# A change to a kernel

A Trainium2 kernel in Tile. Each change is traced through the code before it is run; then its result is given, and at the end why.

## The inputs

From the reference program:

~~~python
D_MODEL = 1024
BATCH = 1
SEQ = 512
DEPTH = 2
DEC_BATCH = 1
DEC_SEQ = 256
PAST_LEN = 128
GRID_W = 64
BLOCK = 128
HEAD_DIM = 64
MIX_WIDTH = D_MODEL
EPS = 1e-6
ROPE_THETA = 10000.0
A_HEADS = 4
A_KV = 2
WINDOW = 128
B_HEADS = 4
B_Q_RANK = 256
B_KV_RANK = 128
B_NOPE = 64
B_ROPE = 32
B_V = 64
C_HEADS = 4
C_KV = 2
D_HEADS = 4
D_QK = 32
D_V = 64
N_ALIBI = A_HEADS + D_HEADS
D_FF = 2816
CONV_W = 3
IN_SIZES = (
    A_HEADS * HEAD_DIM, A_KV * HEAD_DIM, A_KV * HEAD_DIM,
    B_Q_RANK, B_KV_RANK, B_ROPE,
    C_HEADS * HEAD_DIM, C_KV * HEAD_DIM, C_KV * HEAD_DIM,
    D_HEADS * 2 * D_QK, D_HEADS * 2 * D_QK, D_HEADS * D_V,
)
IN_WIDTH = sum(IN_SIZES)
kernel_name = "hybrid_parallel_heads_encoder"
_drawn_inputs = setup_inputs
def setup_inputs(seed: int = 0) -> dict:
    key = jax.random.key(seed)
    ks = jax.random.split(key, 24)
    f32 = jnp.float32
    L = DEPTH
    def nrm(k, shape, scale):
        return jax.random.normal(k, shape, f32) * scale
    def gain(k, shape):
        return 1.0 + 0.05 * jax.random.normal(k, shape, f32)
    return {
        "x_prompt": nrm(ks[0], (BATCH, SEQ, D_MODEL), 1.0),
        "x_sample": nrm(ks[1], (DEC_BATCH, DEC_SEQ, D_MODEL), 1.0),
        "g_attn": gain(ks[2], (L, D_MODEL)),
        "w_in": nrm(ks[3], (L, D_MODEL, IN_WIDTH), D_MODEL ** -0.5),
        "a_sink": nrm(ks[4], (L, A_HEADS), 0.5),
        "b_q_norm": gain(ks[5], (L, B_Q_RANK)),
        "b_w_q_up": nrm(ks[6], (L, B_Q_RANK, B_HEADS * (B_NOPE + B_ROPE)), B_Q_RANK ** -0.5),
        "b_kv_norm": gain(ks[7], (L, B_KV_RANK)),
        "b_w_kv_up": nrm(ks[8], (L, B_KV_RANK, B_HEADS * (B_NOPE + B_V)), B_KV_RANK ** -0.5),
        "c_q_norm": gain(ks[9], (L, HEAD_DIM)),
        "c_k_norm": gain(ks[10], (L, HEAD_DIM)),
        "d_lambda_q1": nrm(ks[11], (L, D_QK), 0.1),
        "d_lambda_k1": nrm(ks[12], (L, D_QK), 0.1),
        "d_lambda_q2": nrm(ks[13], (L, D_QK), 0.1),
        "d_lambda_k2": nrm(ks[14], (L, D_QK), 0.1),
        "d_sub_norm": gain(ks[15], (L, D_V)),
        "w_out": nrm(ks[16], (L, MIX_WIDTH, D_MODEL), MIX_WIDTH ** -0.5),
        "g_ffn": gain(ks[17], (L, D_MODEL)),
        "w_up": nrm(ks[18], (L, D_MODEL, 2 * D_FF), D_MODEL ** -0.5),
        "b_up": nrm(ks[19], (L, 2 * D_FF), 0.02),
        "conv_w": nrm(ks[20], (L, CONV_W, 2 * D_FF), CONV_W ** -0.5),
        "conv_b": nrm(ks[21], (L, 2 * D_FF), 0.02),
        "w_down": nrm(ks[22], (L, D_FF, D_MODEL), D_FF ** -0.5),
        "g_final": gain(ks[23], (D_MODEL,)),
    }
def setup_inputs(seed=0):
    import zlib
    import numpy as np
    out = dict(_drawn_inputs(seed))
    spreads = {}
    factors = {'a_sink': 6.299,
     'b_q_norm': 8.0,
     'b_kv_norm': 7.535,
     'c_q_norm': 8.0,
     'c_k_norm': 8.0,
     'd_lambda_k2': 3.559,
     'b_up': 2.81,
     'conv_b': 2.74}
    for name, (base, spread) in spreads.items():
        noise = np.random.default_rng([zlib.crc32(name.encode()), seed]).standard_normal(out[name].shape)
        drawn = base * np.exp(spread * noise) if base else spread * noise
        out[name] = jnp.asarray(drawn.astype(out[name].dtype))
    for name, factor in factors.items():
        out[name] = (out[name] * factor).astype(out[name].dtype)
    return out
~~~

## The kernel

This version passes the check below. Parts that the changes do not touch are left out, as marked.

~~~python
import math
from contextlib import ExitStack
import numpy as np
import concourse.bass as bass
from concourse import mybir
from concourse._compat import with_exitstack
F32 = mybir.dt.float32
F32R = mybir.dt.float32r
AF = mybir.ActivationFunctionType
ALU = mybir.AluOpType
AX = mybir.AxisListType
PSUM = bass.MemoryType.PSUM
DRAM = bass.MemoryType.DRAM
P = 128
L = 2
KT = 8
TP, TS = 512, 256
T = TP + TS
NT = T // P
SEQ = ((0, TP), (TP, TS))
FT = 22
EPS = 1e-6
NEG = -1.0e30
CHUNKS = ((0, 8), (8, 15), (15, 22))
TILES = {
    "bckv": 768, "bcq0": 512, "bcq1": 640, "ak": 256, "aq0": 0, "aq1": 128,
    "ck": 1184, "cq0": 928, "cq1": 1056, "dk0": 1696, "dq0": 1440, "dk1": 1824, "dq1": 1568,
}
TNAMES = list(TILES)
G_ATTN, G_FFN, BQN, BKVN, CQN, CKN, DSUB, SINK, LAM, BUP, CONVW, CONVB = (
    0, 8, 16, 18, 19, 20, 21, 22, 26, 154, 198, 330)
NPAR = 374
C_ID, C_BLK, C_ONE, C_DQS, C_AT, C_DT, C_KC, C_KS = 0, 128, 130, 131, 133, 517, 1413, 1541
NCON = 1669
WO_PARTS = ((6, 7), (0, 1, 4, 5, 2, 3))
WO_AT = [sum(len(q) for q in WO_PARTS[:i]) for i in range(len(WO_PARTS))]
RING, TMP_BUFS, P_BUFS, PT_BUFS, GH_BUFS = 32, 3, 9, 2, 9
MQ, W_BUFS = 0, 4
LAST_M = 4
WARM = 18
WSPLIT = 512
HOLD, HOLD_Y = 6, 3
ENG = {"xl": "pdd", "wl": "p", "ul": "ppd", "ssA": "p", "ssB": "ppd", "ssC": "ppd", "ssD": "p", "rot": "p",
       "rot2": "d", "cq": "d", "bl": "dpp", "ql": "p", "olD": "p", "ol": "pdd", "olz": "pd", "acc": "ddp",
       "rbc": "d", "pl": "d", "cmb": "d"}
WHOLD, DHOLD = (1, 3), (6, 7)
PLAN = """
dk0.s dq0.s dk1.s dk0.p dq0.p dq1.p dq1.s vd.0 1D0p vd.s ropec 1D0s 1D1p vd.1 1D1s 2D0p 2D0s
dk1.p 1D2p 2D1p 1D2s vac.s vac.0 ak.s 2D1s 1D3p ak.p aq0.p cv6.s 2D2p 2D2s 1A0p vac.1 aq0.s 1D3s
2D3p 1A0s 1A1p 1A1s aq1.p ck.s aq1.s cq0.s 1A2p 2A0p 1A2s 2A0s cq0.p 2A1p 2D3s 1A3s 1A3p ck.p
2A2p 2A3s cq1.p 1C0p 2A2s latkv.p 2C0p 1C0s cv0.p 2A1s cq1.s 1C1p latkv.s latq.s 2C0s 2A3p
latq.p vb.0 ropeb cv7.p 1C1s 2C1p vb.1 ropek ropeq.s vb.s ropeq.p 1C3s 2C1s 1C2p pq0.s cv1.s
pq0.p cv0.s 1C3p 2C3p pk0.p pq1.s cv1.p pk0.s 1C2s cv6.p 1B0p reload 1B0s pk1.s 2C2p 2C2s 1B1p
2B0p pq1.p cv4.s pk1.p cv7.s 1B1s w03.p w01.s w03.s w02.s 2C3s w05.s w07.s 1B2s w06.p 1B2p cv5.s
w07.p 1B3s w00.p 2B1p 2B0s 2B1s w00.s 2B2s 2B3s 1B3p cv2.s cv3.s w06.s 2B2p 2B3p w04.p w04.s
w02.p cv5.p cv3.p w05.p cv2.p w01.p cv4.p
"""
@with_exitstack
def encoder(ctx: ExitStack, tc, a, y):
    nc = tc.nc
    mq = nc.scalar if MQ else nc.sync
    act, dve, pool, pe = nc.scalar, nc.vector, nc.gpsimd, nc.tensor
    cp = ctx.enter_context(tc.tile_pool(name="cp", bufs=1))
    rp = ctx.enter_context(tc.tile_pool(name="rp", bufs=RING))
    wp = ctx.enter_context(tc.tile_pool(name="wp", bufs=W_BUFS))
    pp = ctx.enter_context(tc.tile_pool(name="pp", bufs=2))
    ps = ctx.enter_context(tc.tile_pool(name="ps", bufs=1, space=PSUM))
    dp = ctx.enter_context(tc.tile_pool(name="dp", bufs=1, space=DRAM))
    con = cp.tile([P, NCON], F32, name="con")
    ident = con[:, C_ID:C_ID + P]
    mhalf = cp.tile([P, 12], F32, name="mhalf")
    pool.memset(mhalf, -0.5)
    def bank(tag, bufs):
        return ps.tile([P, 512], F32, tag=tag, bufs=bufs, name=tag)
    def b_mm():
        return bank("mm", 2)
    def b_sc():
        return bank("sc", 2)
    def b_pt():
        return bank("pt", 2)
    def b_o():
        return bank("o", 1)
    def b_r():
        return bank("r", 1)
    def slot(nm, dtype=F32R):
        return rp.tile([P, T], dtype, tag="t", name=nm)
    def tmp(nm="tmp"):
        return pp.tile([P, T], F32, tag="tmp", bufs=TMP_BUFS, name=nm)
    def behind(later, earlier):
        tc.add_manual_dep(later.ins, earlier.ins.name,
                          mybir.DependencyInfo(mybir.DependencyClass.NoSync, mybir.DependencyReason.DATA),
                          reason="issue order")
    lane = {}
    def queue(*ins):
        for i in ins:
            e = i.ins.engine
            if e in lane:
                behind(i, lane[e])
            lane[e] = i
    turn = {}
    def eng(nm):
        i = turn[nm] = turn.get(nm, -1) + 1
        return {"d": dve, "p": pool, "a": act}[ENG[nm][i % len(ENG[nm])]]
    def lo(eng, out, src, hi):
        return eng.tensor_tensor(out, src, hi.bitcast(F32), op=ALU.subtract)
    def load_weights(src, n):
        raw = wp.tile([P, 1024], F32, tag="wraw", bufs=2, name="wraw")
        nc.sync.dma_start(out=raw[:, :n], in_=src)
        return raw
    def weights(src, n):
        raw = load_weights(src, n)
        h = wp.tile([P, 1024], F32R, tag="wh", name="wh")
        l = wp.tile([P, 1024], F32R, tag="wl", name="wl")
        act.activation(h[:, :n], raw[:, :n], AF.Copy)
        for c in range(0, n, WSPLIT):
            sl = slice(c, min(c + WSPLIT, n))
            lo(eng("wl"), l[:, sl], raw[:, sl], h[:, sl])
        return h, l
    def small_weights(src, n):
        raw = wp.tile([P, 1024], F32, tag="wraw", bufs=2, name="uraw")
        nc.sync.dma_start(out=raw[:, :n], in_=src)
        h = wp.tile([P, 256], F32R, tag="uh", bufs=2, name="uh")
        l = wp.tile([P, 256], F32R, tag="ul", bufs=2, name="ul")
        act.activation(h[:, :n], raw[:, :n], AF.Copy)
        lo(eng("ul"), l[:, :n], raw[:, :n], h[:, :n])
        return h, l
    def move(out, in_):
        mq.dma_start(out=out.bitcast(F32), in_=in_.bitcast(F32))
    def acc3(out, terms):
        first = None
        for i, ((ah, al), (bh, bl)) in enumerate(terms):
            m = pe.matmul(out, ah, bh, start=i == 0, stop=False)
            first = first or m
            pe.matmul(out, ah, bl, start=False, stop=False)
            pe.matmul(out, al, bh, start=False, stop=i == len(terms) - 1)
        return first
    def rstd(sqs, n, ncol, dim, banks=None):
        nt = n // P
        b1, b2 = banks or (b_r, b_r)
        s = b1()
        rhs = con[:, C_ONE:C_ONE + 1] if ncol == 1 else con[:, C_BLK:C_BLK + 2]
        for t in range(nt):
            for i, sq in enumerate(sqs):
                m1 = pe.matmul(s[:, t * ncol:(t + 1) * ncol], sq[:, t * P:(t + 1) * P], rhs,
                               start=i == 0, stop=i == len(sqs) - 1)
        out = spread(s, n, ncol, dim, b2)
        marks.insert(0, m1)
        return out
    def spread(s, n, ncol, dim, b2):
        nt = n // P
        r = pp.tile([P, 8], F32, tag="rst", bufs=4, name="rst")
        m = nt * ncol
        m3 = dve.tensor_scalar(r[:, :m], s[:, :m], 1.0 / dim, EPS, op0=ALU.mult, op1=ALU.add)
        pool.tensor_tensor(r[:, :m], r[:, :m], mhalf[:, :m], op=ALU.pow)
        out = b2()
        if ncol > 1:
            w = tmp("rbc")
            wide = w[:, :n].rearrange("p (c d) -> p c d", c=m)
            src = r[:, :m].unsqueeze(2).to_broadcast([P, m, P // ncol])
            e = eng("rbc")
            if e is act:
                act.activation(wide, src, AF.Copy)
            else:
                e.tensor_copy(wide, src)
        for t in range(nt):
            src = w[:, t * P:(t + 1) * P] if ncol > 1 else r[:, t:t + 1].to_broadcast([P, P])
            m2 = pe.transpose(out[:, t * P:(t + 1) * P], src, ident)
        marks[:] = [m2, m3]
        return out
    marks = []
    sums = {}
    normed = []
    def xsquare(x, k, si):
        off, n = SEQ[si]
        sl = slice(off, off + n)
        if "acc" not in sums:
            sums["acc"] = pp.tile([P, T], F32, tag="acc", bufs=1, name="acc")
        acc = sums["acc"]
        if si not in sums:
            sums[si] = [acc[:, sl]]
            act.activation(acc[:, sl], x[k][:, sl], AF.Square)
        else:
            sq = pp.tile([P, TP], F32, tag="ot", bufs=3, name="sq")
            act.activation(sq[:, :n], x[k][:, sl], AF.Square)
            i = eng("acc").tensor_tensor(acc[:, sl], acc[:, sl], sq[:, :n], op=ALU.add)
            if si == 0 and normed and k >= normed[0]:
                behind(i, normed[1])
    def xstat(si):
        r = rstd(sums.pop(si), SEQ[si][1], 1, KT * P, (b_r, b_sc))
        if not (0 in sums or 1 in sums):
            sums.clear()
            normed.clear()
        return r
    def xnorm(x, si, g, xh, xl, r=None, hold=None):
        off, n = SEQ[si]
        sl = slice(off, off + n)
        r = r or xstat(si)
        for k in range(KT):
            t = tmp("xt") if xh else slot("y", F32)
            i = dve.scalar_tensor_tensor(t[:, :n], x[k][:, sl], g[:, k:k + 1], r[:, :n], op0=ALU.mult, op1=ALU.mult)
            if hold and k >= hold[0]:
                behind(i, hold[1])
            if xh is None:
                nc.sync.dma_start(out=y[:, k * T + off:k * T + off + n], in_=t[:, :n])
            else:
                act.activation(xh[k][:, sl], t[:, :n], AF.Copy)
                lo(eng("xl"), xl[k][:, sl], t[:, :n], xh[k][:, sl])
        if si == 1:
            normed[:] = [HOLD, i]
    def pair_tiles(nm):
        h = [slot(f"{nm}h{k}") for k in range(KT)]
        l = [slot(f"{nm}l{k}") for k in range(KT)]
        return h, l
    def attention(l, x, par, sm, xin, loads, ready):
        lam_init = 0.8 - 0.6 * math.exp(-0.3 * l)
        def small(nm, n):
            return pp.tile([P, n], F32, tag=nm, bufs=1, name=nm)
        xh, xl = xin if xin else pair_tiles("x")
        g = par[:, G_ATTN:G_ATTN + KT]
        wcache = {}
        def wt(nm):
            if nm not in wcache:
                wcache[nm] = weights(a["w_in"][l, TNAMES.index(nm)], 1024)
            return wcache[nm]
        def proj(nm, si):
            h, lw = wt(nm)
            off, n = SEQ[si]
            out = b_mm()
            acc3(out[:, :n], [((h[:, k * P:(k + 1) * P], lw[:, k * P:(k + 1) * P]),
                               (xh[k][:, off:off + n], xl[k][:, off:off + n])) for k in range(KT)])
            return out
        def nat_weights(src, w):
            parts = []
            for k0, k1 in ((0, 3), (3, 6), (6, 8)) if w > 256 else ((0, 4), (4, 8)):
                parts.append((k0, weights(src[:, k0 * w:k1 * w], (k1 - k0) * w)))
            def at(k):
                k0, (h, lw) = [q for q in parts if q[0] <= k][-1]
                c = (k - k0) * w
                return h[:, c:c + w], lw[:, c:c + w]
            return at
        def nat(at, w, t):
            out = b_mm()
            sl = slice(t * P, (t + 1) * P)
            acc3(out[:, :w], [((xh[k][:, sl], xl[k][:, sl]), at(k)) for k in range(KT)])
            return out
        def v_split(vs, t, src):
            for i, v in enumerate(vs):
                s = src[:, 128 * i:128 * i + 128].rearrange("p (h d) -> p h d", h=2)
                act.activation(v[:, t, :, 0:64], s, AF.Copy)
                dve.tensor_tensor(v[:, t, :, 64:128], s, v[:, t, :, 0:64].bitcast(F32), op=ALU.subtract)
        def new_v1(nm):
            return [sm.tile([P, NT, 2, P], F32R, tag="v", bufs=4, name=nm)]
        def new_v(nm):
            return new_v1(nm + "0") + new_v1(nm + "1")
        def p_tile():
            return sm.tile([P, 512], F32, tag="p", bufs=P_BUFS, name="p")
        def stat(nm):
            return pp.tile([P, 4], F32, tag=nm, bufs=6, name=nm)
        def scale_rows(nm, t, r):
            e = eng(nm)
            if e is act:
                act.activation(t, t, AF.Copy, scale=r)
            else:
                e.tensor_scalar(t, t, r, 1.0, op0=ALU.mult, op1=ALU.mult)
        def turned(pt, w):
            ph = sm.tile([P, 512], F32R, tag="ph", bufs=PT_BUFS, name="ph")
            pl = sm.tile([P, 512], F32R, tag="pl", bufs=PT_BUFS, name="pl")
            act.activation(ph[:, :w], pt[:, :w], AF.Copy)
            if eng("pl") is dve:
                lo(dve, pl[:, :w], pt[:, :w], ph[:, :w])
            else:
                act.activation(pl[:, :w].bitcast(F32), pt[:, :w], AF.Copy)
                lo(pool, pl[:, :w], pl[:, :w].bitcast(F32), ph[:, :w])
            return ph, pl
        def pv(vt, hv, j, dst, si, probs):
# ... lines 276 to 307 left out
            ot = pp.tile([P, TP], F32, tag="ot", bufs=3, name="ot")
# ... lines 309 to 311 left out
        def score(out, mms, q0, k0, n):
            for i, (q, k) in enumerate(mms):
                pe.matmul(out, q[:, q0:q0 + P], k[:, k0:k0 + n], start=i == 0, stop=i == len(mms) - 1)
        def plain(nm, mms, si):
# ... lines 316 to 341 left out
            return probs
        def biased(jobs, escale, sink=None):
            mx, nm, s = stat("mx"), stat("nm"), stat("s")
            m = len(jobs)
# ... lines 346 to 359 left out
        def out_tile(m):
            if m not in o32:
                o32[m] = slot(f"o{m}", F32)
            return o32[m]
        a_q, a_k = {}, {}
        def halves(j):
            return slice(64 * j, 64 * j + 64), slice(64 - 64 * j, 128 - 64 * j)
        def dup_k(dst, j):
            r, q = halves(j)
            for t in dst:
                move(t[q, :], t[r, :])
        def a_proj_q(t, si, src):
            off, n = SEQ[si]
            sl = slice(off, off + n)
            for j in range(2):
                h = 2 * t + j
                if h not in a_q:
                    a_q[h] = slot(f"aq{h}")
                r, q = halves(j)
                scale = 0.125 * 2.0 ** (h + 1)
                act.activation(a_q[h][r, sl], src[r, :n], AF.Copy, scale=scale)
                dve.scalar_tensor_tensor(a_q[h][q, sl], src[r, :n], scale, a_q[h][r, sl].bitcast(F32),
                                         op0=ALU.mult, op1=ALU.subtract)
        def split_k(store, nm, si, src):
            off, n = SEQ[si]
            for j in range(2):
                first = j not in store
                if first:
                    store[j] = (slot(f"{nm}h{j}"), slot(f"{nm}l{j}"))
                r, _ = halves(j)
                kh, kl = store[j]
                act.activation(kh[r, off:off + n], src[r, :n], AF.Copy)
                lo(dve, kl[r, off:off + n], src[r, :n], kh[r, off:off + n])
                if not first:
                    dup_k((kh, kl), j)
        def gqa_mms(q, k):
            return [(q, part) for part in k]
        class AHead:
            def __init__(self, h):
                self.h = h
                self.probs = {}
            def prepare(self):
                pass
# ... lines 403 to 424 left out
            def second(self, si):
                h = self.h
                pv(v_a[0], h // 2, h % 2, out_tile(h // 2), si, self.probs[si])
        c_q, c_k = {}, {}
        rope = {}
        def load_rope(nm):
            t = sm.tile([P, 2, TP], F32, tag="rope", bufs=1, name="rope" + nm)
            nc.sync.dma_start(out=t, in_=a["rope_" + nm].rearrange("p (c t) -> p c t", c=2))
            rope[nm] = t
        SWAP = [(i + 16) % 32 for i in range(32)]
        def rotate(t, tab, n):
            u = tmp("rot")
            dve.stream_shuffle(u[:, :n], t[:, :n], SWAP)
            eng("rot").tensor_tensor(t[:, :n], t[:, :n], tab[:, 0, :n], op=ALU.mult)
            eng("rot2").tensor_tensor(u[:, :n], u[:, :n], tab[:, 1, :n], op=ALU.mult)
            dve.tensor_tensor(t[:, :n], t[:, :n], u[:, :n], op=ALU.add)
        def c_prep(src, n, gain):
            sq, t = tmp("csq"), tmp("ct")
            act.activation(sq[:, :n], src[:, :n], AF.Square)
            act.activation(t[:, :n], src[:, :n], AF.Copy, scale=gain)
            r = rstd([sq], n, 2, 64)
            rotate(t, rope["c"], n)
            dve.tensor_tensor(t[:, :n], t[:, :n], r[:, :n], op=ALU.mult)
            return t
        def c_proj_q(t, si, src):
            off, n = SEQ[si]
            z = c_prep(src, n, gcq)
            for j in range(2):
                h = 2 * t + j
                if h not in c_q:
                    c_q[h] = slot(f"cq{h}")
                r, q = halves(j)
                act.activation(c_q[h][r, off:off + n], z[r, :n], AF.Copy)
                lo(eng("cq"), c_q[h][q, off:off + n], z[r, :n], c_q[h][r, off:off + n])
        def c_proj_k(si, src):
            split_k(c_k, "ck", si, c_prep(src, SEQ[si][1], par[:, CKN:CKN + 1]))
        class CHead:
            def __init__(self, h):
                self.h = h
                self.probs = {}
            def prepare(self):
                pass
            def first(self, si):
                self.probs[si] = plain("ssC", gqa_mms(c_q[self.h], c_k[self.h // 2]), si)
            def second(self, si):
                h = self.h
                pv(v_c[0], h // 2, h % 2, out_tile(4 + h // 2), si, self.probs[si])
        BSC = 96.0 ** -0.5
        b_lat, b_st = {}, {}
        def b_norm(names, srcs, gain, si):
            off, n = SEQ[si]
            sqs, ts = [], []
            for i, src in enumerate(srcs):
                sq, t = tmp("bsq"), tmp("bt")
                act.activation(sq[:, :n], src[:, :n], AF.Square)
                act.activation(t[:, :n], src[:, :n], AF.Copy, scale=gain[:, i:i + 1])
                sqs.append(sq)
                ts.append(t)
            r = rstd(sqs, n, 1, P * len(srcs))
            for nm, t in zip(names, ts):
                if nm not in b_lat:
                    b_lat[nm] = (slot(nm + "h"), slot(nm + "l"))
                h, lw = b_lat[nm]
                dve.tensor_tensor(t[:, :n], t[:, :n], r[:, :n], op=ALU.mult)
                act.activation(h[:, off:off + n], t[:, :n], AF.Copy)
                lo(eng("bl"), lw[:, off:off + n], t[:, :n], h[:, off:off + n])
        def up(w, names, si):
            off, n = SEQ[si]
            out = b_mm()
            wh, wl = w
            terms = []
            for i, nm in enumerate(names):
                h, lw = b_lat[nm]
                c = slice(i * P, (i + 1) * P)
                terms.append(((wh[:, c], wl[:, c]), (h[:, off:off + n], lw[:, off:off + n])))
            acc3(out[:, :n], terms)
            return out
        def up_q(t):
            return small_weights(a["w_qup"][l, t], 256)
        def b_rope_q(si):
            if "q" not in bst:
                bst["q"] = (slot("qrh"), slot("qrl"))
                bst["qw"] = up_q(2)
            qh, ql = bst["q"]
            off, n = SEQ[si]
            src = up(bst["qw"], ("q0", "q1"), si)
            t = tmp("qr")
            act.activation(t[:, :n], src[:, :n], AF.Copy, scale=BSC)
            rotate(t, rope["b"], n)
            act.activation(qh[:, off:off + n], t[:, :n], AF.Copy)
            lo(eng("ql"), ql[:, off:off + n], t[:, :n], qh[:, off:off + n])
        def b_rope_k(kr):
            u = pp.tile([P, NT, 32], F32, tag="kru", bufs=1, name="kru")
            kc = con[:, C_KC:C_KC + 128].rearrange("p (t d) -> p t d", t=4)
            ks = con[:, C_KS:C_KS + 128].rearrange("p (t d) -> p t d", t=4)
            for t0, t1 in ((0, 4), (4, 6)):
                m = t1 - t0
                dve.tensor_tensor(u[:, t0:t1, 0:16], kr[:, t0:t1, 16:32], ks[:, :m, 0:16], op=ALU.mult)
                dve.tensor_tensor(u[:, t0:t1, 16:32], kr[:, t0:t1, 0:16], ks[:, :m, 16:32], op=ALU.mult)
                dve.tensor_tensor(kr[:, t0:t1, :], kr[:, t0:t1, :], kc[:, :m, :], op=ALU.mult)
            dve.tensor_tensor(kr, kr, u, op=ALU.add)
            out = slot("krs")
            for si, (off, n) in enumerate(SEQ):
                pt = b_r()
                for t in range(n // P):
                    pe.transpose(pt[:32, t * P:(t + 1) * P], kr[:, off // P + t, :], ident)
                act.activation(out[0:32, off:off + n], pt[:32, :n], AF.Copy)
                lo(dve, out[32:64, off:off + n], pt[:32, :n], out[0:32, off:off + n])
            return out
        def b_pair(what, t, si):
            names, scale = (("kv",), 1.0) if what == "k" else (("q0", "q1"), BSC)
            first = (what, t) not in bst
            if first:
# ... lines 538 to 544 left out
            for j in range(2):
                hi, lw = b_st[what, 2 * t + j]
                r, _ = halves(j)
                act.activation(hi[0:64, sl], src[r, :n], AF.Copy, scale=scale)
                dve.scalar_tensor_tensor(lw[0:64, sl], src[r, :n], scale, hi[0:64, sl].bitcast(F32),
                                         op0=ALU.mult, op1=ALU.subtract)
            if first:
                return
            for j in range(2):
                h = 2 * t + j
                hi, lw = b_st[what, h]
                if what == "k":
                    move(hi[64:96, :], bst["k"][0:32, :])
                    move(lw[64:96, :], bst["k"][32:64, :])
                else:
                    move(hi[64:96, :], bst["q"][0][32 * h:32 * h + 32, :])
                    move(lw[64:96, :], bst["q"][1][32 * h:32 * h + 32, :])
        def b_values(w, t):
            out = b_mm()
            h, lw = b_lat["kv"]
            sl = slice(t * P, (t + 1) * P)
            acc3(out[:, :256], [((h[:, sl], lw[:, sl]), (w[0][:, :256], w[1][:, :256]))])
            v_split(v_b, t, out)
        class BHead:
            def __init__(self, h):
                self.h = h
                self.probs = {}
            def prepare(self):
                pass
            def first(self, si):
                (qh, ql), (kh, kl) = b_st["q", self.h], b_st["k", self.h]
                self.probs[si] = plain("ssB", [(qh[:96, :], kh[:96, :]), (qh[:96, :], kl[:96, :]), (ql[:96, :], kh[:96, :])],
                                       si)
            def second(self, si):
                h = self.h
                pv(v_b[h // 2], h % 2, h % 2, out_tile(2 + h // 2), si, self.probs[si])
        d_hl, d_st = {}, {}
        def d_parts(what, t):
            if (what, t) not in d_hl:
                d_hl[what, t] = (slot("dh"), slot("dl"))
            return d_hl[what, t]
        def d_stack(what, t):
            h, lw = d_hl[what, t]
            for j in range(4):
                st = d_st[what, 4 * t + j] = slot(f"d{what}{4 * t + j}")
                for i, part in enumerate((h, lw, h) if what == "q" else (h, h, lw)):
                    move(st[32 * i:32 * i + 32, :], part[32 * j:32 * j + 32, :])
        def d_proj(what, t, si, src):
            off, n = SEQ[si]
            sl = slice(off, off + n)
            first = (what, t) not in d_hl
            h, lw = d_parts(what, t)
            if what == "q":
                sc = con[:, C_DQS + t:C_DQS + t + 1]
                act.activation(h[:, sl], src[:, :n], AF.Copy, scale=sc)
                dve.scalar_tensor_tensor(lw[:, sl], src[:, :n], sc, h[:, sl].bitcast(F32),
                                         op0=ALU.mult, op1=ALU.subtract)
            else:
                act.activation(h[:, sl], src[:, :n], AF.Copy)
                lo(dve, lw[:, sl], src[:, :n], h[:, sl])
            if not first:
                d_stack(what, t)
        class DHead:
            def __init__(self, h):
                self.h = h
                self.probs = {}
            def prepare(self):
                self.st = {(what, m): d_st[what, 2 * self.h + m][:96, :] for m in range(2) for what in "qk"}
            def first(self, si):
                h = self.h
                off, n = SEQ[si]
                nt = n // P
                probs = []
                pq = (p_tile(), p_tile()) if si else None
                for g in range(0, nt, 2):
                    jobs = []
                    for m in range(2):
                        for i in (g, g + 1):
                            u = 384 - i * P
                            p = pq[m][:, i * n:(i + 1) * n] if si else p_tile()
                            jobs.append(([(self.st["q", m], self.st["k", m])], off + i * P, off, n, p,
                                         con[:, C_DT + u:C_DT + u + n]))
                    _, s = biased(jobs, 2.0 ** -(5 + h))
                    dve.reciprocal(s, s)
                    dve.tensor_scalar(s[:, 2:4], s[:, 2:4], nlam, None, op0=ALU.mult)
                    for i in range(2):
                        p, p2 = jobs[i][4], jobs[2 + i][4]
                        scale_rows("ssD", p, s[:, i:i + 1])
                        eng("cmb").scalar_tensor_tensor(p, p2, s[:, 2 + i:3 + i], p, op0=ALU.mult, op1=ALU.add)
                        probs.append((p, 0, n))
                self.probs[si] = probs
            def second(self, si):
                h = self.h
                pv(v_d[h // 2], h % 2, h % 2, out_tile(6 + h // 2), si, self.probs[si])
        def start():
            rx = pp.tile([P, T], F32, tag="acc", bufs=1, name="rx")
            span = [slice(o, o + n) for o, n in SEQ]
            sums, rs = {}, {}
            def hi(si, k):
                queue(act.activation(xh[k][:, span[si]], x[k][:, span[si]], AF.Copy, scale=g[:, k:k + 1]))
            def low(si, k):
                queue(dve.scalar_tensor_tensor(xl[k][:, span[si]], x[k][:, span[si]], g[:, k:k + 1],
                                               xh[k][:, span[si]].bitcast(F32), op0=ALU.mult, op1=ALU.subtract))
            def square(si, k, e):
                n = SEQ[si][1]
                sq = pp.tile([P, TP], F32, tag="ot", bufs=3, name="sq")
                src = x[k][:, span[si]]
                queue(act.activation(sq[:, :n], src, AF.Square) if e is act else
                      dve.tensor_tensor(sq[:, :n], src, src, op=ALU.mult))
                return sq
            def add(si, sq):
                if si not in sums:
                    sums[si] = (b_r(), [])
                s, i = sums[si]
                i.append(sq)
                nt = SEQ[si][1] // P
                for t in range(nt):
                    queue(pe.matmul(s[:, t:t + 1], sq[:, t * P:(t + 1) * P], con[:, C_ONE:C_ONE + 1],
                                    start=len(i) == 1 and t == 0, stop=len(i) == KT and t == nt - 1))
            def scale(si):
                r = rs[si] = spread(sums[si][0], SEQ[si][1], 1, KT * P, b_sc)
                queue(*marks)
                return r
            def keep(si):
                queue(act.activation(rx[:, span[si]], rs[si][:, :SEQ[si][1]], AF.Copy))
            raw = {}
            def load(nm):
                raw[nm] = load_weights(a["w_in"][l, TNAMES.index(nm)], 1024)
            def whi(nm):
                wcache[nm] = (wp.tile([P, 1024], F32R, tag="wh", name="wh"), wp.tile([P, 1024], F32R, tag="wl", name="wl"))
                queue(act.activation(wcache[nm][0], raw[nm], AF.Copy))
            def wlo(nm, *engines):
                h, lw = wcache[nm]
                for i, e in enumerate(engines):
                    c = slice(512 * i, 512 * i + 512)
                    queue(lo(e, lw[:, c], raw[nm][:, c], h[:, c]))
            def project(nm, si, each=lambda k: None):
                h, lw = wcache[nm]
                out = b_mm()[:, :SEQ[si][1]]
                for k in range(KT):
                    c = slice(k * P, (k + 1) * P)
                    queue(pe.matmul(out, h[:, c], xh[k][:, span[si]], start=k == 0, stop=False),
                          pe.matmul(out, h[:, c], xl[k][:, span[si]], start=False, stop=False),
                          pe.matmul(out, lw[:, c], xh[k][:, span[si]], start=False, stop=k == KT - 1))
                    each(k)
                return out
            def evict(nm, si, src):
                what, t = nm[1], int(nm[2])
                h, lw = d_parts(what, t)
                n = SEQ[si][1]
                z = tmp("dx")
                if what == "q":
                    i = dve.scalar_tensor_tensor(z[:, :n], src, con[:, C_DQS + t:C_DQS + t + 1], rx[:, span[si]],
                                                 op0=ALU.mult, op1=ALU.mult)
                else:
                    i = dve.tensor_tensor(z[:, :n], src, rx[:, span[si]], op=ALU.mult)
                queue(i)
                yield
                queue(act.activation(h[:, span[si]], z[:, :n], AF.Copy))
                yield
                queue(lo(dve, lw[:, span[si]], z[:, :n], h[:, span[si]]))
                gone.append((nm, si))
                yield
            gone = []
            load("dk0")
            load("dq0")
            loads()
            load("dk1")
            load("dq1")
            for k in range(KT):
                hi(1, k)
                low(1, k)
            sq = [square(1, k, e) for k, e in ((0, act), (1, dve), (2, act))]
            whi("dk0")
            for k, e in ((3, dve), (4, act), (5, dve), (6, act), (7, dve)):
                add(1, sq.pop(0))
                sq.append(square(1, k, e))
            for q in sq:
                add(1, q)
            wlo("dk0", pool, dve)
            whi("dq0")
            scale(1)
            hi(0, 0)
            sq = [square(0, 0, act)]
            wlo("dq0", dve, dve)
            keep(1)
            low(0, 0)
            e0 = evict("dk0", 1, project("dk0", 1))
            hi(0, 1)
            sq.append(square(0, 1, act))
            next(e0)
            low(0, 1)
            next(e0)
            e1 = evict("dq0", 1, project("dq0", 1))
            hi(0, 2)
            next(e0)
            low(0, 2)
            next(e1)
            hi(0, 3)
            next(e1)
            low(0, 3)
            next(e1)
            for k in range(4, KT):
                hi(0, k)
                low(0, k)
            whi("dk1")
            wlo("dk1", dve, dve)
            def each(k):
                if k < KT - 2:
                    sq.append(square(0, k + 2, act))
                add(0, sq[k])
            e0 = evict("dk0", 0, project("dk0", 0, each))
            whi("dq1")
            wlo("dq1", dve, dve)
            scale(0)
            keep(0)
            e1 = evict("dk1", 1, project("dk1", 1))
            for e in (e0, e1, e0, e1, e0, e1):
                next(e)
            e0 = evict("dq1", 1, project("dq1", 1))
            for e in (e0, e0, e0):
                next(e)
            lane.clear()
            xnorm(x, 1, g, xh, xl, rs[1])
            for nm in ("dq0", "dq1"):
                for _ in evict(nm, 0, project(nm, 0)):
                    pass
            lane.clear()
            xnorm(x, 0, g, xh, xl, rs[0])
            for nm in ("dk0", "dq0", "dk1", "dq1"):
                if (nm, 0) in gone:
                    d_stack(nm[1], int(nm[2]))
            return [f"{nm}.{'ps'[si]}" for nm, si in gone]
        done = []
        if not xin:
            done = start()
        else:
            xnorm(x, 0, g, xh, xl)
        nsink = small("nsink", 4)
        dve.tensor_scalar(nsink, par[:, SINK:SINK + 4], -1.0, None, op0=ALU.mult)
        lam = small("lam", 2)
        lt = small("lt", 32)
        for i in range(2):
            c = LAM + 64 * i
            dve.tensor_tensor_reduce(lt, par[:, c:c + 32], par[:, c + 32:c + 64], 1.0, 0.0,
                                     ALU.mult, ALU.add, accum_out=lam[:, i:i + 1])
        act.activation(lam, lam, AF.Exp)
        nlam = small("nlam", 1)
        dve.tensor_scalar(nlam, lam[:, 1:2], -lam_init, None, op0=ALU.add)
        dve.tensor_tensor(nlam, nlam, lam[:, 0:1], op=ALU.subtract)
        gsub = small("gsub", 1)
        dve.tensor_scalar(gsub, par[:, DSUB:DSUB + 1], 1.0 - lam_init, None, op0=ALU.mult)
        gcq = small("gcq", 1)
        dve.tensor_scalar(gcq, par[:, CQN:CQN + 1], 0.125, None, op0=ALU.mult)
        if not xin:
            nc.sync.dma_start(out=con[:, C_AT:], in_=a["con"][:, C_AT:])
        if l:
            xd = dp.tile([P, KT * T], F32, tag="xd", bufs=1, name="xd")
            for k in range(KT):
                nc.sync.dma_start(out=xd[:, k * T:(k + 1) * T], in_=x[k])
        else:
            xd = a["x"]
        kr = pp.tile([P, NT, 32], F32, tag="kr", bufs=1, name="kr")
        v_a, v_b, v_c, v_d = [], [], [], []
        nat_w, bst, xn, oh, ol = {}, {}, [], {}, {}
        def values_ac(ts):
            if "ac" not in nat_w:
                nat_w["ac"] = nat_weights(a["w_n1"][l], 288)
                v_a.extend(new_v1("va"))
                v_c.extend(new_v1("vc"))
            for t in ts:
                src = nat(nat_w["ac"], 288, t)
                v_split((v_a[0], v_c[0]), t, src)
                act.activation(kr[:, t, :], src[:, 256:288], AF.Copy)
        def values_d(ts):
            if "d" not in nat_w:
                nat_w["d"] = nat_weights(a["w_n2"][l], 256)
                v_d.extend(new_v("vd"))
            for t in ts:
                v_split(v_d, t, nat(nat_w["d"], 256, t))
        def latent_kv(si):
            b_norm(("kv",), [proj("bckv", si)], par[:, BKVN:BKVN + 1], si)
        def latent_q(si):
            b_norm(("q0", "q1"), [proj("bcq0", si), proj("bcq1", si)], par[:, BQN:BQN + 2], si)
        def convert(m, si):
# ... lines 830 to 834 left out
            if m >= 6:
                sq, t = tmp("dsq"), tmp("dt")
                act.activation(sq[:, :n], src, AF.Square)
                r = rstd([sq], n, 2, 64)
                dve.scalar_tensor_tensor(t[:, :n], src, gsub, r[:, :n], op0=ALU.mult, op1=ALU.mult)
                src = t[:, :n]
            act.activation(oh[m][:, sl], src, AF.Copy)
            lo(eng("olz" if m in WO_PARTS[-1][-1:] else "olD" if m >= 6 else "ol"), ol[m][:, sl], src, oh[m][:, sl])
        def values_b(ts):
            if not v_b:
                v_b.extend(new_v("vb"))
                bst["vw"] = small_weights(a["w_kvup"][l][:, 256:512], 256)
            for t in ts:
                b_values(bst["vw"], t)
        def rope_k():
            bst["k"] = b_rope_k(kr)
        def reload():
            for k in range(KT):
                t = slot(f"x{k}", F32)
                nc.sync.dma_start(out=t, in_=xd[:, k * T:(k + 1) * T])
                xn.append(t)
        def wout(part, m, si):
            ks = WO_PARTS[part]
            nk = len(ks)
            per = KT // nk if nk in (1, 2, 4) else 1
            if (part, m // per) not in wo_w:
# ... lines 861 to 863 left out
            off, n = SEQ[si]
            out = (b_pt if part == len(WO_PARTS) - 1 and m % 2 else b_mm)()
            terms = []
            for i, k in enumerate(ks):
                c = (m % per * nk + i) * P
                terms.append(((wh[:, c:c + P], wl[:, c:c + P]), (oh[k][:, off:off + n], ol[k][:, off:off + n])))
            i = acc3(out[:, :n], terms)
            if part == len(WO_PARTS) - 1 and si == 0 and m in WHOLD and len(marks) > 0:
                behind(i, marks[WHOLD.index(m)])
            dve.tensor_tensor(xn[m][:, off:off + n], out[:, :n], xn[m][:, off:off + n], op=ALU.add)
        heads = {}
        for h in range(4):
            heads[f"A{h}"], heads[f"B{h}"], heads[f"C{h}"], heads[f"D{h}"] = AHead(h), BHead(h), CHead(h), DHead(h)
        wo_w = {}
        def run(nm, fn, *args):
            return lambda si: fn(*args, si, proj(nm, si))
        steps = {
            "ak": run("ak", split_k, a_k, "ak"), "aq0": run("aq0", a_proj_q, 0), "aq1": run("aq1", a_proj_q, 1),
            "ck": run("ck", c_proj_k), "cq0": run("cq0", c_proj_q, 0), "cq1": run("cq1", c_proj_q, 1),
            "dk0": run("dk0", d_proj, "k", 0), "dk1": run("dk1", d_proj, "k", 1),
            "dq0": run("dq0", d_proj, "q", 0), "dq1": run("dq1", d_proj, "q", 1),
            "latkv": latent_kv, "latq": latent_q, "ropeq": b_rope_q,
            "pk0": lambda si: b_pair("k", 0, si), "pk1": lambda si: b_pair("k", 1, si),
            "pq0": lambda si: b_pair("q", 0, si), "pq1": lambda si: b_pair("q", 1, si),
        }
        for m in range(KT):
            steps[f"cv{m}"] = lambda si, m=m: convert(m, si)
            for part in range(len(WO_PARTS) - 1):
                steps[f"w{part}{m}"] = lambda si, part=part, m=m: wout(part, m, si)
        tiles = {"0": (0, 1), "1": (2, 3), "s": (4, 5)}
        values = {"vac": values_ac, "vd": values_d, "vb": values_b}
        whole = {"ropec": lambda: load_rope("c"), "ropeb": lambda: load_rope("b"), "ropek": rope_k, "reload": reload}
        for tok in PLAN.split():
# ... lines 897 to 913 left out
            else:
                for q in "ps".index(si),:
                    steps[nm](q)
        last = len(WO_PARTS) - 1
        e = KT - LAST_M
        for m, si in [(m, si) for m in range(e) for si in (1, 0)] + [(m, si) for si in (1, 0) for m in range(e, KT)]:
            wout(last, m, si)
            xsquare(xn, m, si)
            if (m, si) == (KT - 1, 1):
                u = ready(xn)
        return xn, u
    def mlp(l, x, par, mp, u, ready):
        xh, xl = u
        g = par[:, G_FFN:G_FFN + KT]
        xnorm(x, 0, g, xh, xl)
        def upw(col):
            return weights(a["w_up"][l, col], 1024)
        tiles, bufs = {}, {}
        def up(col, si):
            if col not in tiles:
                tiles[col] = upw(col)
                hb = mp.tile([P, T + 3], F32, tag="hb", bufs=3, name="hb")
                bufs[col] = hb
                for c in (0, TP + 1, T + 2):
                    pool.memset(hb[:, c:c + 1], 0.0)
            w, hb = tiles[col], bufs[col]
            off, n = SEQ[si]
            out = b_mm() if si == 0 else b_pt()
            acc3(out[:, :n], [((w[0][:, k * P:(k + 1) * P], w[1][:, k * P:(k + 1) * P]),
                               (xh[k][:, off:off + n], xl[k][:, off:off + n])) for k in range(KT)])
            act.activation(hb[:, 1 + off + si:1 + off + si + n], out[:, :n], AF.Identity,
                           bias=par[:, BUP + col:BUP + col + 1])
        def conv(col):
            hb = bufs[col]
            t = mp.tile([P, T + 1], F32, tag="cv", bufs=4, name="cv")
            w = CONVW + 3 * col
            act.activation(t, hb[:, 1:T + 2], AF.Identity, bias=par[:, CONVB + col:CONVB + col + 1],
                           scale=par[:, w + 1:w + 2])
            dve.scalar_tensor_tensor(t, hb[:, 0:T + 1], par[:, w:w + 1], t, op0=ALU.mult, op1=ALU.add)
            dve.scalar_tensor_tensor(t, hb[:, 2:T + 3], par[:, w + 2:w + 3], t, op0=ALU.mult, op1=ALU.add)
            return t
        seq = [(c, 1) for c in (0, FT, 1)] + [(c, 0) for c in (0, FT, 1)] + [(FT + 1, 0), (FT + 1, 1)]
        seq += [(c, si) for i in range(2, FT) for c in (i, FT + i) for si in (0, 1)]
        def ff(i):
            while seq and not (i in tiles and FT + i in tiles and (i, 0) not in seq and (i, 1) not in seq
                               and (FT + i, 0) not in seq and (FT + i, 1) not in seq):
                up(*seq.pop(0))
            ta = conv(i)
            tb = conv(FT + i)
            act.activation(ta, ta, AF.Silu)
            dve.tensor_tensor(ta, ta, tb, op=ALU.mult)
            gh = mp.tile([P, T], F32R, tag="gh", bufs=GH_BUFS, name="gh")
            gl = slot("gl")
            act.activation(gh[:, :TP], ta[:, :TP], AF.Copy)
            act.activation(gh[:, TP:], ta[:, TP + 1:], AF.Copy)
            lo(dve, gl[:, :TP], ta[:, :TP], gh[:, :TP])
            lo(dve, gl[:, TP:], ta[:, TP + 1:], gh[:, TP:])
            return gh, gl
        def down(gs, f0, f1):
            last = f1 == FT
            order = [(m, si) for m in range(KT) for si in (0, 1)]
            if last:
# ... lines 976 to 1011 left out
    def norm_sample(nm, l, col):
        def go(x):
            h, lw = pair_tiles(nm)
            xnorm(x, 1, par[l][:, col:col + KT], h, lw)
            return h, lw
        return go
    x = [slot(f"x{k}", F32) for k in range(KT)]
    par = {}
    def warm(n):
        if n:
            w = b_mm()
            for _ in range(n):
                pe.matmul(w, zero[:, :P], zero[:, :512], start=True, stop=True)
    def load_par(l, q=nc.sync):
        par[l] = cp.tile([P, NPAR], F32, tag="par", bufs=1, name="par")
        q.dma_start(out=par[l], in_=a["par"][l])
    def load_x(si):
        off, n = SEQ[si]
        for k in range(KT):
            nc.sync.dma_start(out=x[k][:, off:off + n], in_=a["x"][:, k * T + off:k * T + off + n])
    def more_loads():
        load_x(0)
    zero = rp.tile([P, 2 * T], mybir.dt.bfloat16, tag="t", name="zero")
# ... lines 1035 to 1040 left out
    gf = cp.tile([P, KT], F32, name="gf")
    nc.sync.dma_start(out=gf, in_=a["gfin"])
    def next_norm(l):
        def go(x):
            if l == L:
                return [xstat(0)]
            load_par(l)
            return norm_sample("x", l, G_ATTN)(x)
        return go
    for l in range(L):
        with tc.tile_pool(name="at", bufs=1, reuse_waits="tile") as sm:
            x, u = attention(l, x, par[l], sm, xin, more_loads, norm_sample("u", l, G_FFN))
        with tc.tile_pool(name="ml", bufs=1, reuse_waits="tile") as mp:
            xin = mlp(l, x, par[l], mp, u, next_norm(l + 1))
    rs = xstat(1)
    xnorm(x, 0, gf, None, None, xin[0], (HOLD_Y, marks[2]))
    xnorm(x, 1, gf, None, None, rs)
def _constants():
    f = np.float32
    con = np.zeros((P, NCON), f)
# ... lines 1061 to 1073 left out
    def cs(ps):
        ang = (ps[:, None] * inv[None, :]).astype(f)
        return np.cos(ang).astype(f), np.sin(ang).astype(f)
# ... lines 1077 to 1079 left out
    b = np.stack([np.tile(np.concatenate([c, c], 1).T, (4, 1)), np.tile(np.concatenate([-s, s], 1).T, (4, 1))], 1)
# ... lines 1081 to 1085 left out
def _tiles(w, cols):
    k = w.shape[0] // P
    return np.stack([w[:, c:c + P].reshape(k, P, P).transpose(1, 0, 2).reshape(P, k * P) for c in cols])
def _rows(w):
    k = w.shape[0] // P
    return w.reshape(k, P, -1).transpose(1, 0, 2).reshape(P, -1)
def _pack(i):
# ... lines 1093 to 1111 left out
    def col(v):
        return v.reshape(-1, P).T
    def rep(v):
        return np.broadcast_to(v.reshape(1, -1), (P, v.size))
    par = []
    for l in range(L):
        cw = i["conv_w"][l].reshape(3, 44, P).transpose(2, 1, 0).reshape(P, 132)
        lam = np.concatenate([i["d_lambda_q1"][l], i["d_lambda_k1"][l], i["d_lambda_q2"][l], i["d_lambda_k2"][l]])
        par.append(np.concatenate([
            col(i["g_attn"][l]), col(i["g_ffn"][l]), col(i["b_q_norm"][l]), col(i["b_kv_norm"][l]),
            col(np.tile(i["c_q_norm"][l], 2)), col(np.tile(i["c_k_norm"][l], 2)), col(np.tile(i["d_sub_norm"][l], 2)),
# ... lines 1123 to 1127 left out
def kernel(**inputs):
# ... lines 1129 to 1133 left out
    aps = {n: nc.dram_tensor(n, v.shape, mybir.dt.from_np(v.dtype), kind="ExternalInput").ap()
           for n, v in arrays.items()}
    y = nc.dram_tensor("y", (P, KT * T), F32, kind="ExternalOutput").ap()
# ... lines 1137 to 1142 left out
~~~

## The check

Each version is built for the chip and then run in the instruction-level simulator with its race detector on. The run must end, and the outputs must be finite and agree with the reference within bounds. A version can fail by a data race, a semaphore race, a deadlock, NaN or inf, wrong values, a read of memory that it has not written, or a refusal by the build. The simulator fills memory that was never written with NaN and refuses most reads of bytes that still belong to an earlier tile. Tile gives a tile its slot at its first write; tiles of one tag take their slots in the order in which the code first writes them, while other ready work may be reordered; a deadlock over slots is found when the kernel is built.

## Change 1, to the kernel above

~~~diff
--- before.py
+++ after.py
@@ -37,7 +37,7 @@
 RING, TMP_BUFS, P_BUFS, PT_BUFS, GH_BUFS = 32, 3, 9, 2, 9
 MQ, W_BUFS = 0, 4
 LAST_M = 4
-WARM = 18
+WARM = 26
 WSPLIT = 512
 HOLD, HOLD_Y = 6, 3
 ENG = {"xl": "pdd", "wl": "p", "ul": "ppd", "ssA": "p", "ssB": "ppd", "ssC": "ppd", "ssD": "p", "rot": "p",
@@ -645,24 +645,23 @@
             def low(si, k):
                 queue(dve.scalar_tensor_tensor(xl[k][:, span[si]], x[k][:, span[si]], g[:, k:k + 1],
                                                xh[k][:, span[si]].bitcast(F32), op0=ALU.mult, op1=ALU.subtract))
-            def square(si, k, e):
+            def square(si, k, e, sq=None, c=0):
                 n = SEQ[si][1]
-                sq = pp.tile([P, TP], F32, tag="ot", bufs=3, name="sq")
+                if sq is None:
+                    sq = pp.tile([P, TP], F32, tag="ot", bufs=3, name="sq")
                 src = x[k][:, span[si]]
-                queue(act.activation(sq[:, :n], src, AF.Square) if e is act else
-                      dve.tensor_tensor(sq[:, :n], src, src, op=ALU.mult))
+                queue(act.activation(sq[:, c:c + n], src, AF.Square) if e is act else
+                      dve.tensor_tensor(sq[:, c:c + n], src, src, op=ALU.mult))
                 return sq
-            def add(si, sq):
+            def total(si, sq, k, last):
                 if si not in sums:
-                    sums[si] = (b_r(), [])
-                s, i = sums[si]
-                i.append(sq)
+                    sums[si] = b_r()
                 nt = SEQ[si][1] // P
                 for t in range(nt):
-                    queue(pe.matmul(s[:, t:t + 1], sq[:, t * P:(t + 1) * P], con[:, C_ONE:C_ONE + 1],
-                                    start=len(i) == 1 and t == 0, stop=len(i) == KT and t == nt - 1))
+                    queue(pe.matmul(sums[si][:, t:t + 1], sq[:, t * P:(t + 1) * P], con[:, C_ONE:C_ONE + 1],
+                                    start=k + t == 0, stop=k == last and t == nt - 1))
             def scale(si):
-                r = rs[si] = spread(sums[si][0], SEQ[si][1], 1, KT * P, b_sc)
+                r = rs[si] = spread(sums[si], SEQ[si][1], 1, KT * P, b_sc)
                 queue(*marks)
                 return r
             def keep(si):
@@ -684,9 +683,10 @@
                 for k in range(KT):
                     c = slice(k * P, (k + 1) * P)
                     queue(pe.matmul(out, h[:, c], xh[k][:, span[si]], start=k == 0, stop=False),
-                          pe.matmul(out, h[:, c], xl[k][:, span[si]], start=False, stop=False),
-                          pe.matmul(out, lw[:, c], xh[k][:, span[si]], start=False, stop=k == KT - 1))
+                          pe.matmul(out, h[:, c], xl[k][:, span[si]], start=False, stop=False))
                     each(k)
+                for k in range(KT):
+                    queue(pe.matmul(out, lw[:, k * P:(k + 1) * P], xh[k][:, span[si]], start=False, stop=k == KT - 1))
                 return out
             def evict(nm, si, src):
                 what, t = nm[1], int(nm[2])
@@ -714,56 +714,65 @@
             for k in range(KT):
                 hi(1, k)
                 low(1, k)
-            sq = [square(1, k, e) for k, e in ((0, act), (1, dve), (2, act))]
+            sq = {}
+            def squares(k):
+                sq[k] = square(1, k, act)
+                square(1, k + 1, dve, sq[k], TS)
+            def each(k):
+                if k == 3:
+                    squares(6)
+                if k % 2:
+                    total(1, sq[k - 1], k - 1, KT - 1)
+                    total(1, sq[k - 1][:, TS:], k, KT - 1)
+            squares(0)
+            squares(2)
             whi("dk0")
-            for k, e in ((3, dve), (4, act), (5, dve), (6, act), (7, dve)):
-                add(1, sq.pop(0))
-                sq.append(square(1, k, e))
-            for q in sq:
-                add(1, q)
+            squares(4)
             wlo("dk0", pool, dve)
             whi("dq0")
+            ok0 = project("dk0", 1, each)
+            wlo("dq0", dve, dve)
+            oq0 = project("dq0", 1)
+            acc = tmp("accp")
+            def pair(k):
+                hi(0, k)
+                if k:
+                    s = square(0, k, act)
+                else:
+                    queue(act.activation(acc[:, :TP], x[0][:, span[0]], AF.Square))
+                low(0, k)
+                if k:
+                    queue(dve.tensor_tensor(acc[:, :TP], acc[:, :TP], s, op=ALU.add))
+            for k in range(3):
+                pair(k)
             scale(1)
-            hi(0, 0)
-            sq = [square(0, 0, act)]
-            wlo("dq0", dve, dve)
             keep(1)
-            low(0, 0)
-            e0 = evict("dk0", 1, project("dk0", 1))
-            hi(0, 1)
-            sq.append(square(0, 1, act))
+            e0, e1 = evict("dk0", 1, ok0), evict("dq0", 1, oq0)
             next(e0)
-            low(0, 1)
+            pair(3)
             next(e0)
-            e1 = evict("dq0", 1, project("dq0", 1))
-            hi(0, 2)
+            next(e1)
+            pair(4)
             next(e0)
-            low(0, 2)
             next(e1)
-            hi(0, 3)
+            pair(5)
             next(e1)
-            low(0, 3)
-            next(e1)
-            for k in range(4, KT):
-                hi(0, k)
-                low(0, k)
+            pair(6)
+            pair(7)
             whi("dk1")
             wlo("dk1", dve, dve)
-            def each(k):
-                if k < KT - 2:
-                    sq.append(square(0, k + 2, act))
-                add(0, sq[k])
-            e0 = evict("dk0", 0, project("dk0", 0, each))
+            ok0 = project("dk0", 0)
+            total(0, acc, 0, 0)
             whi("dq1")
+            ok1 = project("dk1", 1)
+            scale(0)
             wlo("dq1", dve, dve)
-            scale(0)
             keep(0)
-            e1 = evict("dk1", 1, project("dk1", 1))
+            e0, e1 = evict("dk0", 0, ok0), evict("dk1", 1, ok1)
             for e in (e0, e1, e0, e1, e0, e1):
                 next(e)
-            e0 = evict("dq1", 1, project("dq1", 1))
-            for e in (e0, e0, e0):
-                next(e)
+            for _ in evict("dq1", 1, project("dq1", 1)):
+                pass
             lane.clear()
             xnorm(x, 1, g, xh, xl, rs[1])
             for nm in ("dq0", "dq1"):
~~~

### Trace

1. The hunks, in order.
 - `WARM` 18 → 26: more warm-up matmuls on one "mm" bank, reading `zero` (ring tag "t").
 - `square` may now write at column `c` of a given tile; tag "ot", 3 slots.
 - `add` becomes `total`, with explicit `k`/`last` flags; bank "r", 1 slot. `scale` takes `sums[si]` directly.
 - `project` sends the `lw` matmuls in a second loop; bank "mm", 2 slots.
 - The body of `start` is rebuilt: paired sample squares, both sample projections before `scale(1)`, prompt squares summed in `acc = tmp("accp")` (tag "tmp", 3 slots), and `dk1`, `dq1` moved around `scale(0)`.

2. `WARM`. Each warm matmul has `start=True, stop=True` on the same `w` and reads `zero[:, :P]`. The count changes only time. Ring use: `zero` 1 + x 8 + xh 8 + xl 8 = 25, and four `dh`/`dl` pairs make 33 against `RING` 32. The 33rd is `dl` of dq1. Its first write comes long after the warm matmuls in PE order, and `zero` has no other printed reader, so its slot is free by then.

3. `square` with an offset. `squares(0)` has ACT write `sq[0][:, 0:256]` from x[0] and DVE write `sq[0][:, 256:512]` from x[1], since `c=TS=256`, n=256. The tile is [P, 512], so the end is exactly 512. `total(1, sq[k - 1][:, TS:], k, KT - 1)` slices t=0 to 256:384 and t=1 to 384:512. Every column read has a writer. Pairs are 0/1, 2/3, 4/5, 6/7, so all eight x tiles are counted once.

4. Flags in `total`. Does a group on the shared bank lose its sum? `start=k + t == 0` parses as `(k + t) == 0`.
 - Sample: (k0,t0) starts and clears the bank's bits; (k0,t1) has no start and overwrites column 1, whose bit is clear; (k1,t0) and later ones add. k=3: both add. (k7,t1) stops.
 - Prompt: one call with k=0, last=0; t0 starts, t1..t3 overwrite clear columns, t3 stops.
 The Trainium skill's PSUM page gives this behaviour: the first matmul clears bits over the whole bank, later unflagged ones overwrite where clear and add where set. The sums come out right.

5. `total` runs inside an open group of `project("dk0", 1, each)`. Does its start clear the projection's bits? The projection is in an "mm" bank and `sums[1]` is in the "r" bank. Two live tiles have different banks, and clearing reaches only one bank. No harm.

6. The split loop in `project`. k=0 starts; sixteen `h` products follow without stop; then eight `lw` products, the last with `stop=k == KT - 1`. All 24 products write the same columns. Only the order of fp32 addition changes. `lw` is written by `wlo` before each call: dk0 before; for dq0, `wlo("dq0", dve, dve)` stands between the two projections; dk1 before `project("dk0", 0)`; dq1's before its own project. `ok1` uses dk1's pair only.

7. "ot" slots. First writes: sq[0], sq[2], sq[4] fill the three. sq[6] is written in `each(3)`, and needs sq[0] released. Its last readers are the totals in `each(1)`, earlier on the PE lane. Do those wait on anything behind sq[6]? They need `squares(0)`, `whi("dk0")` and the sample xh, xl of k 0 and 1, all ahead on ACT and DVE. In `each(3)`, `squares(6)` precedes totals 2 and 3, but these read sq[2], already written. Total 7 reads sq[6] and is placed after it. Then prompt s1 takes sq[2]'s slot, s2 sq[4]'s, s3 sq[6]'s, and s4 needs s1's, released by the DVE add in pair(1). No cycle.

8. "tmp" slots, now that `accp` is held long. First writes: accp in pair(0), dx of dk0 sample, dx of dq0 sample: three. The fourth, dx of dk0 prompt, needs one of them. The sample dx tiles are released by their `lo`, which run before it; accp itself is released by `total(0, acc, 0, 0)`, which precedes that evict and does not wait on it. Whichever slot is chosen becomes free. The fifth and sixth (dk1, dq1) follow likewise.

9. "mm" slots, with two outputs now held together. `w`, then ok0, then oq0 replacing `w`. `ok0 = project("dk0", 0)` needs the sample dk0 bank back, through DVE `z`, which needs `keep(1)`, which needs `scale(1)`. Do `scale(1)`'s transposes sit ahead on PE? `queue(*marks)` puts m2 after oq0's last matmul, and it is traced before the next project. dk1 sample needs oq0's bank, released by e1's first step. dq1 sample needs dk0 prompt's bank, released after `keep(0)`; `scale(0)` is placed before that project. This resolves without a cycle.

10. Lanes on DVE and ACT around `scale(1)`. DVE: squares(6) half, wlo dq0 twice, low0, low1, add1, low2, add2, then m3, z of dk0. ACT: squares(6), hi0, Square into acc, hi1, s1, hi2, s2, keep(1), hi3, s3, h of dk0. m3 waits on the totals; PE reaches them needing wlo dk0 and, for oq0, wlo dq0, both ahead of m3. z waits for keep(1), which waits for m2, which waits for the pow after m3. h of dk0 waits for z; DVE's add3 waits for s3, which is ahead of h on ACT. pair(4) and e0's `lo` follow h. Every edge points back in the trace.

11. "r" and "sc". `sums[0]` is first written by `total(0, ...)`, after m3 for `sums[1]` was traced; m3 is its only reader, so the single bank frees. `rs[1]` and `rs[0]` take the two "sc" slots; rs[1] is held to `xnorm(x, 1, ...)`, rs[0] to the last xnorm. No third "sc" tile appears in `start`.

12. Raw weights, 2 slots. dk1's load needs dk0's raw after `wlo("dk0", pool, dve)`; dq1's needs dq0's after `wlo("dq0", dve, dve)`. `whi("dk1")` and `whi("dq1")` stand later. W_BUFS 4 covers the four pairs.

13. Prompt sum. acc begins as x[0]², written by ACT with no earlier read. pair(1)..pair(7) each add one `s` of 512 columns: eight terms. pairs 0-2, 3, 4, 5, 6, 7 are all called once. hi and low of all k precede `project("dk0", 0)`. Total reads `acc[:, 0:512]`, all written.

14. Generators. e0 receives three `next` calls and e1 three, so `gone.append` runs for dk0 and dq0 sample; then e0, e1 three times each; the `for` exhausts dq1. `gone` thus covers the same pairs, `d_stack` runs for all with prompt done, and the returned tokens match. Generators bind `src` at creation, so reusing names ok0, e0 is safe.

15. Legality. DVE adds SBUF fp32 tiles all starting at partition 0; pool touches no PSUM; `sq` and `acc` are fp32 as matmul operands, as the previous squares were. The omitted lines around `zero` and the first loads cannot be checked here.

16. Weighing: no fault survived. The riskiest new access is sq[6] reusing sq[0]'s slot in the middle of the dk0 projection, closed by `if k % 2: total(1, sq[k - 1], k - 1, KT - 1)` having run at k=1. Next is the long-lived accp in "tmp", closed by `total(0, acc, 0, 0)` before the prompt evict. The forecast is a pass.

Verdict before the run: it passes the check (chance of passing: 88 in 100).

### Result

The version passed the check.

## Why change 1 passed

A near version read memory that it had not written, or went out of bounds:

~~~text
RuntimeError: Attempt to read data for sbuf tensor wl_184 (id: 44) accessed memory that's uninitialized
~~~

From that version to this one (the hunks that bear on the fault; one other is left out):

~~~diff
--- before.py
+++ after.py
@@ -683,7 +684,8 @@
                     c = slice(k * P, (k + 1) * P)
                     queue(pe.matmul(out, h[:, c], xh[k][:, span[si]], start=k == 0, stop=False),
-                          pe.matmul(out, h[:, c], xl[k][:, span[si]], start=False, stop=False),
-                          pe.matmul(out, lw[:, c], xh[k][:, span[si]], start=False, stop=k == KT - 1))
+                          pe.matmul(out, h[:, c], xl[k][:, span[si]], start=False, stop=False))
                     each(k)
+                for k in range(KT):
+                    queue(pe.matmul(out, lw[:, k * P:(k + 1) * P], xh[k][:, span[si]], start=False, stop=k == KT - 1))
                 return out
             def evict(nm, si, src):
@@ -713,14 +715,20 @@
                 hi(1, k)
                 low(1, k)
-            sq = [square(1, k, e) for k, e in ((0, act), (1, dve), (2, act))]
+            sq = {}
+            def squares(k):
+                sq[k] = square(1, k, act)
+                square(1, k + 1, dve, sq[k], TS)
+            def each(k):
+                if k == 3:
+                    squares(6)
+                if k % 2:
+                    total(1, sq[k - 1], k - 1, KT - 1)
+                    total(1, sq[k - 1][:, TS:], k, KT - 1)
+            squares(0)
+            squares(2)
             whi("dk0")
-            def each(k):
-                total(1, sq[k], k, KT - 1)
-                if k + 3 < KT:
-                    sq.append(square(1, k + 3, act if k % 2 else dve))
-                if k == 1:
-                    wlo("dk0", pool, dve)
-                if k == 3:
-                    whi("dq0")
+            squares(4)
+            wlo("dk0", pool, dve)
+            whi("dq0")
             ok0 = project("dk0", 1, each)
             wlo("dq0", dve, dve)
~~~

The easiest place to break was the low half of dk0's weights. `project` reads `lw`, and something must write it earlier in the code. Here `wlo("dk0", pool, dve)` stands before `ok0 = project("dk0", 1, each)`, and the `lw` matmuls form a second loop after all eight `each(k)` calls.

The near version had neither protection. Its `project` issued `pe.matmul(out, lw[:, c], ...)` for k=0 and k=1 before the `each(1)` that called `wlo("dk0", pool, dve)`. Those reads of `lw` came first in code order, so no write existed for them to depend on. The message names `wl_184` as uninitialized. That this is dk0's low tile is likely, since the tag matches and only dk0's `wlo` moved relative to its reads.

The deciding rule comes from the code and the message: a read is tied only to writes traced before it. Either edit alone would put the write first (not run).

The other new accesses also hold. `squares(6)` reuses a slot only after the totals of `each(1)`, and `k + t == 0` starts each sum exactly once in the single "r" bank, which the two sums use one after the other.

On a chip. No chip run of this version is shown, and a pass in the simulator leaves that open.

The trace in hindsight. The forecast was right. Step 6 decided it: it names the `wlo` ahead of every `project` call, the very order that the near version lacked. Its ranking in step 16 put slot reuse first and left this order out, though step 6 had already closed it. Step 10 is loose on one point, without effect on the verdict: the totals do not read what `wlo("dk0", pool, dve)` writes, and all of them are issued in `each(k)`, before the second loop sends the first `lw` matmul; the last total needs its DVE half only because the DVE square of `squares(6)` stands behind it on the DVE lane. Step 2's account of `zero` rested partly on left-out lines. The pass settles the open doubts over the "ot", "tmp", "mm" and ring slots: the build found no deadlock over them.

To carry over. When a write is moved into a callback run inside a loop that reads the same tile, list the reads traced before the callback's first effective call; here `lw` at k=0 and k=1 preceded the `wlo` in `each(1)`.
